# A change to a kernel

A Trainium2 kernel in raw Bass. Each change is traced through the code before it is run; then its result is given, and at the end why.

## The inputs

From the reference program:

~~~python
D_MODEL = 1024
BATCH = 1
SEQ = 256
DEPTH = 1
N_MEM = 256
MIX_WIDTH = D_MODEL
ML_HEADS = 4
ML_WIDTH = MIX_WIDTH // 2
ML_HEAD_DIM = ML_WIDTH // ML_HEADS
ML_CHUNK = 64
ML_CONV = 4
SWA_HEAD_DIM = 64
SWA_WIDTH = MIX_WIDTH - ML_WIDTH
SWA_HEADS = SWA_WIDTH // SWA_HEAD_DIM
SWA_KV_HEADS = SWA_HEADS // 4
SWA_GROUP = SWA_HEADS // SWA_KV_HEADS
SWA_KV_WIDTH = SWA_KV_HEADS * SWA_HEAD_DIM
WINDOW = 128
BLOCK = 128
REL_BUCKETS = 32
REL_MAX_DIST = 128
XA_HEADS = 4
XA_HEAD_DIM = D_MODEL // XA_HEADS
D_FF = 256 * ((8 * D_MODEL // 3 + 255) // 256)
FFN_CONV = 3
ALPHA = (2.0 * DEPTH) ** 0.25
BETA = (8.0 * DEPTH) ** -0.25
EPS = 1e-5
IN_SPLITS = (2 * ML_WIDTH, 3 * ML_WIDTH, 4 * ML_WIDTH, 4 * ML_WIDTH + ML_HEADS, 4 * ML_WIDTH + 2 * ML_HEADS, 4 * ML_WIDTH + 2 * ML_HEADS + SWA_WIDTH, 4 * ML_WIDTH + 2 * ML_HEADS + SWA_WIDTH + SWA_KV_WIDTH)
N_IN = IN_SPLITS[-1] + SWA_KV_WIDTH
f32 = jnp.float32
SC_WIDTH = D_MODEL // 4
SC_GROUPS = 4
SC_KERNEL = 3
def setup_inputs(seed=0):
    out = dict(first_inputs(seed))
    for name, value in second_inputs(seed + 1).items():
        if name != "x":
            out[name + "_2"] = value
    return out
def setup_inputs(seed=0):
    import zlib
    import numpy as np
    out = dict(_drawn_inputs(seed))
    spreads = {}
    factors = {'ml_conv_b': 8.0,
     'ml_i_bias': 42.468,
     'ml_norm_g': 4.99,
     'swa_sinks': 8.0,
     'ffn_conv_b': 5.156,
     'ssm_conv_b_2': 8.0,
     'ssm_d_2': 4.127,
     'ssm_norm_w_2': 5.217}
    for name, (base, spread) in spreads.items():
        noise = np.random.default_rng([zlib.crc32(name.encode()), seed]).standard_normal(out[name].shape)
        drawn = base * np.exp(spread * noise) if base else spread * noise
        out[name] = __import__('jax').numpy.asarray(drawn.astype(out[name].dtype))
    for name, factor in factors.items():
        out[name] = (out[name] * factor).astype(out[name].dtype)
    return out
~~~

## The kernel

This version passes the check below. Parts that the changes do not touch are left out, as marked.

~~~python
from contextlib import ExitStack
import numpy as np
import concourse.bass as bass
from concourse import mybir
F32 = mybir.dt.float32
F32R = mybir.dt.float32r
ALU = mybir.AluOpType
ACT = mybir.ActivationFunctionType
AX = mybir.AxisListType.X
T = 256
ALPHA = 2.0 ** 0.25
LN_EPS = 1e-5
RMS_EPS = 1e-6
# ... lines 14 to 18 left out
VEC = {}
# ... lines 20 to 31 left out
CON = {"ident": 0, "mneg": 128, "mstrict": 256, "tri": 384, "ones": 512, "o128": 640, "o256": 768,
       "o1024": 896}
NC_ = 897
class Queue:
    def __init__(self, sem):
        self.sem, self.n, self.todo, self.seen = sem, 0, [], {}
    def wait(self, *tokens):
        need = {}
        for t in tokens:
            if t is not None:
                k = id(t[0])
                if t[1] > self.seen.get(k, 0) and t[1] > need.get(k, (None, 0))[1]:
                    need[k] = t
        for k, (sem, v) in need.items():
            self.seen[k] = v
            self.todo.append(lambda e, s=sem, v=v: e.wait_ge(s, v))
    def do(self, fn, *tokens, inc=True):
        self.wait(*tokens)
# ... lines 50 to 53 left out
        self.todo.append(lambda e: fn(e).then_inc(self.sem, 1))
        return (self.sem, self.n)
    def now(self):
        return (self.sem, self.n)
class Bank:
    def __init__(self, ap):
        self.ap, self.free, self.held = ap, [], False
class Banks:
    def __init__(self, banks):
        self.banks, self.i = banks, 0
    def get(self):
        while True:
            b = self.banks[self.i % len(self.banks)]
            self.i += 1
            if not b.held:
                return b
def build(nc, A, out):
    with ExitStack() as ctx:
        def sb(name, cols, dt=F32):
# ... lines 73 to 75 left out
        PE, AC, DV, SP, GP = (Queue(sem(n)) for n in ("s_pe", "s_act", "s_dve", "s_sp", "s_pool"))
        con = sb("con", NC_)
# ... lines 78 to 81 left out
        X = sb("X", 2048)[:, :].rearrange("p (k t) -> p k t", t=T)
        INH = sb("INH", 2048, F32R)[:, :].rearrange("p (k t) -> p k t", t=T)
        INL = sb("INL", 2048, F32R)[:, :].rearrange("p (k t) -> p k t", t=T)
        HIH = sb("HIH", 22 * T, F32R)[:, :].rearrange("p (k t) -> p k t", t=T)
        HIL = sb("HIL", 22 * T, F32R)[:, :].rearrange("p (k t) -> p k t", t=T)
        SQ = sb("SQ", 1024)[:, :].rearrange("p (a n) -> p a n", a=2)
# ... lines 88 to 90 left out
        SMALL = sb("small", 448)
        CB = sb("cb", 1024)
        bk = [Bank(ctx.enter_context(nc.psum_tensor(f"ps{i}", [128, 512], F32))[:, :]) for i in range(8)]
        lin, att = Banks(bk[0:3]), Banks(bk[3:8])
        ROWS = [SQ[:, i // 2, (i % 2) * T:(i % 2 + 1) * T] for i in range(4)] + [st[:, i, :] for i in range(3)]
# ... lines 96 to 103 left out
        def C(name, n=128, p=128):
            return con[0:p, CON[name]:CON[name] + n]
        def V(name, i=0, n=1, p=128):
            return vec[0:p, VEC[name] + i:VEC[name] + i + n]
        def act(o, i, f, *w, **kw):
            return AC.do(lambda e: e.activation(o, i, f, **kw), *w)
        def tt(o, a, b, op, *w):
            return DV.do(lambda e: e.tensor_tensor(o, a, b, op), *w)
        def ts(o, a, s1, s2, op0, op1, *w):
            if op1 is None:
                return DV.do(lambda e: e.tensor_scalar(o, a, s1, None, op0), *w)
            return DV.do(lambda e: e.tensor_scalar(o, a, s1, s2, op0, op1), *w)
        def stt(o, a, s, b, op0, op1, *w):
            return DV.do(lambda e: e.scalar_tensor_tensor(out=o, in0=a, scalar=s, in1=b, op0=op0, op1=op1), *w)
        def copy(o, i, *w):
            return DV.do(lambda e: e.tensor_copy(o, i), *w)
        def recip(o, i, *w):
            return DV.do(lambda e: e.reciprocal(o, i), *w)
        def rstd(o, v, eps, *w):
            t = ts(o, v, eps, None, ALU.add, None, *w)
            return t, recip(o, o, act(o, o, ACT.Sqrt, t))
        def mm(o, l, r, *w, start=True, stop=True, inc=False):
            return PE.do(lambda e: e.matmul(o, l, r, start=start, stop=stop, skip_group_check=True), *w, inc=inc)
        def tr(o, i, ident, *w, inc=False):
            return PE.do(lambda e: e.transpose(o, i, ident), *w, inc=inc)
        nsem = [0]
        def dma(o, i, *w, s=None, q=None):
# ... lines 131 to 134 left out
            q.wait(*w)
            q.todo.append(lambda e: e.dma_start(o, i).then_inc(s, 16))
# ... lines 137 to 150 left out
        def add(key, w, c0, kt, mod=0, spread=False):
# ... lines 152 to 237 left out
        used = [0]
# ... lines 239 to 243 left out
        def load():
# ... lines 245 to 247 left out
            if plan[i][3] is None:
                rval[s] += 16
                dma(raw[:, s * 1024:(s + 1) * 1024], plan[i][1], *rfree[s], s=rsem[s])
            for ps, ks, cs, src in plan[i][1] if plan[i][3] is not None else ():
                rval[s] += 16
                dma(rawv(s)[ps, ks, cs], src, *rfree[s], s=rsem[s])
# ... lines 254 to 257 left out
        t_vec = dma(vec[:, :], A["vecs"])
        t_con = dma(con[:, :], A["consts"])
        t_cb = dma(CB[:, :], bass.AP(tensor=A["c"].tensor, offset=0, ap=[[0, 128], [1, 1024]]))
        MOD = SMALL[:, 168:424]
        GM = MOD[:, 72:104]
        t_sc = None
        hooks = []
        def mod_step(g, w, t):
# ... lines 266 to 275 stand in the diff
            i = staged[0]
            if i >= len(plan):
                return
            while loaded[0] <= min(i, len(plan) - 1):
                load()
            staged[0] += 1
            key, _, n, kind = plan[i]
            s, t = where[i]
            if kind is None:
                rfree[s] = [mod_step(key[1], raw[:, s * 1024:(s + 1) * 1024], t)]
                return
            src = rawv(s)[:, 0:n, :]
            if kind:
                h = nhl[0] % NHL
                nhl[0] += 1
                hi, lo, fr = hlv(hir, h)[:, 0:n, :], hlv(lor, h)[:, 0:n, :], hfree[h]
                assert fr is not None, "its last reader is not issued yet"
                hfree[h] = None
            else:
                h = None
                hi, lo, fr = HIH[:, key[1]:key[1] + n, :], HIL[:, key[1]:key[1] + n, :], []
            if kind == "pairs":
                for j in range(2):
                    sv = src.rearrange("p k (g j d) -> p k g j d", g=2, j=2)[:, :, :, j, :]
                    hv, lv = (x[:, :, 128 * j:128 * j + 128].rearrange("p k (g d) -> p k g d", g=2) for x in (hi, lo))
                    a = act(hv, sv, ACT.Copy, t, *fr)
                    b = tt(lv, sv, hv.bitcast(F32), ALU.subtract, t, a, *fr)
            else:
                a = act(hi, src, ACT.Copy, t, *fr)
                b = tt(lo, src, hi.bitcast(F32), ALU.subtract, t, a, *fr)
            rfree[s] = [a, b]
            where[i] = (h, a, b)
        def take(key, k0):
            while plan[used[0]][3] is None:
                used[0] += 1
            i = used[0]
            assert plan[i][0] == (key, k0), (plan[i][0], key, k0)
            used[0] += 1
            while staged[0] <= i:
                stage()
            n = sum(1 for p in plan[i + 1:staged[0]] if p[3] is not None)
            while n < AHEAD and staged[0] < len(plan) and (not plan[staged[0]][3] or hfree[nhl[0] % NHL] is not None):
                n += plan[staged[0]][3] is not None
# ... lines 319 to 324 left out
        class Inp:
            def __init__(self, hi, lo):
                self.hi, self.lo, self.tok, self.free = hi, lo, {}, []
            def put(self, k, n, src, *w):
                a = act(self.hi[:, k:k + n, :], src, ACT.Copy, *w, *self.free)
                b = tt(self.lo[:, k:k + n, :], src, self.hi[:, k:k + n, :].bitcast(F32), ALU.subtract,
                       a, *w, *self.free)
                for j in range(k, k + n):
                    self.tok[j] = (a, b)
                return b
        def three(o, lh, ll, rh, rl, start, stop):
            mm(o, lh, rh, start=start, stop=False)
            mm(o, lh, rl, start=False, stop=False)
            return PE.do(lambda e: e.matmul(o, ll, rh, start=False, stop=stop, skip_group_check=True), inc=stop)
# ... lines 339 to 346 left out
        def linears_g(keys, kt, x, outs=None):
            bs = [lin.get() for _ in keys]
            default = lambda p: [(p[:, 0:256], "f", lambda w, k: w[:, k, 0:128]),
                                 (p[:, 256:512], "f", lambda w, k: w[:, k, 128:256])]
            oo = [(outs or default)(b.ap) for b in bs]
            first = [True] * len(keys)
            done = [None] * len(keys)
            for b in bs:
# ... lines 355 to 365 stand in the diff
                            if kind == "f":
                                cv = rest[0]
                                done[c] = three(o, cv(hi, k), cv(lo, k), x.hi[:, kk, :], x.lo[:, kk, :], first[c], last)
                            else:
                                tk = slice(rest[0] * 128, rest[0] * 128 + 128)
                                cv = rest[1]
                                done[c] = three(o, x.hi[:, kk, tk], x.lo[:, kk, tk], cv(hi, k), cv(lo, k), first[c], last)
                            first[c] = False
                        if k == n - 1:
                            if not last:
                                fn = PE.todo.pop()
                                hfree[h] = [PE.do(fn)]
                            else:
                                hfree[h] = [done[c]]
                if k0 + HALF < kt:
                    yield
            return list(zip(bs, done))
# ... lines 383 to 387 left out
        def wide2(ap):
            return ap.rearrange("p (b t) -> p b t", t=T)
        xin = Inp(INH, INL)
        for t, (k, n) in zip(t_xs, ((0, 2), (2, 2), (4, 4))):
            xin.put(k, n, X[:, k:k + n, :], t)
            if k == 0:
                stage()
        def split(name, *w):
            src, hi, lo = vec[:, VEC[name]:VEC[name] + 64], HIH[:, 20, 0:64], HIL[:, 20, 0:64]
            a = act(hi, src, ACT.Copy, t_vec, *w)
            b = tt(lo, src, hi.bitcast(F32), ALU.subtract, a, *w)
            return (*(v.rearrange("p (k c) -> p k c", c=8) for v in (hi, lo)), (a, b))
        def conv2(o, ps, K, wname, bname, nb, i, *w):
            wv = lambda j, b: V(wname, j * nb + i + b)
            t = [None, None]
            for b in range(2):
                p = ps[:, b * T:(b + 1) * T]
                t[b] = act(o[:, b, :], p, ACT.Identity, *w, scale=wv(K - 1, b), bias=V(bname, i + b))
# ... lines 406 to 418 left out
        SQT = fat(4)
        SKV = fat(2)
# ... lines 421 to 424 left out
        def bias_table():
# ... lines 426 to 436 left out
            ts_ = []
            for h in range(8):
                src = bass.AP(tensor=sv.tensor, offset=h * 128 * 384 + 127, ap=[[383, 128], [1, 256]])
# ... lines 440 to 447 left out
        for c in range(4):
# ... lines 449 to 456 left out
            if c == 1:
                g = lin.get()
                PE.wait(*g.free, *tw)
# ... lines 460 to 474 left out
                Mx, FM = ab, fg
                t10 = DV.do(lambda e: e.tensor_tensor_scan(Mx, U, U, 0.0, ALU.max, ALU.max), t9)
                t_fm = tt(FM, Fc, Mx, ALU.add, t10)
# ... lines 478 to 488 left out
        def projections():
            def o_gate(c):
                b, t = yield from linear_g(("o", c), 8, xin)
                got["o", c] = act(OG[:, 2 * c:2 * c + 2, :], wide2(b.ap), ACT.Sigmoid, t)
# ... lines 493 to 499 left out
            got["skv"] = copy(SKV.rearrange("p a t -> p (a t)"), b.ap, t)
            b.free = [got["skv"]]
            yield
            for c in range(2):
                b, t = yield from linear_g(("sq", c), 8, xin)
                got["sq"] = copy(SQT[:, 2 * c:2 * c + 2, :], wide2(b.ap), t)
# ... lines 506 to 512 left out
            for c in range(4):
                b, t = yield from linear_g(("kv", c), 8, mem)
                b.free = [act(KC[:, 2 * c:2 * c + 2, :], wide2(b.ap), ACT.Copy, t)]
                t_kc.append(b.free[0])
                yield
            for c in range(4):
                b, t = yield from linear_g(("kv", 4 + c), 8, mem, lambda p: [
                    (p[:, 256 * m:256 * m + 256], "t", m, lambda w, k: w[:, k, :]) for m in range(2)])
                b.free = [act(VC[:, :, 256 * c:256 * c + 256], wide2(b.ap), ACT.Copy, t)]
                t_kc.append(b.free[0])
                yield
        at[0] = tmp0
        def ml_arena():
            return fa(3).rearrange("p (h n) -> p h n", h=2), fat(2), fat(2)
        ml_arenas = [ml_arena() for _ in range(2)]
        b = att.get()
        PE.wait(t9, t_con, *b.free)
# ... lines 530 to 560 stand in the diff
                t = mm(b0.ap[:, h * T:(h + 1) * T], QK[:, 4 + h0 + h, 0:128], QK[:, h0 + h, :], inc=h == 1)
            PE.wait(*b1.free)
            for h in range(2):
                tb = mm(b1.ap[:, h * 128:(h + 1) * 128], QK[:, 4 + h0 + h, 128:256], QK[:, h0 + h, 128:256], inc=h == 1)
            t = stt(AR[:, :, 0:256], wide2(b0.ap), 128 ** -0.5, AR[:, :, 0:256], ALU.mult, ALU.mult, t, tw)
            b0.free = [t]
            tS = stt(AR[:, :, 256:384], b1.ap[:, 0:256].rearrange("p (h n) -> p h n", h=2), 128 ** -0.5,
                     AR[:, :, 256:384], ALU.mult, ALU.mult, tb)
            b1.free = [tS]
# ... lines 570 to 602 stand in the diff
            yield 1
        def swa(gg, at0, fr, bo):
            at[0] = at0
            LG = fa(6).rearrange("p (j n) -> p j n", j=4)
            PT = fa(6).rearrange("p (x j q) -> p x j q", x=3, j=4)
            SM = SMALL[:, 8 + 80 * gg:40 + 80 * gg]
            mx, nm, rs, es = (SM[:, 8 * i:8 * i + 8].rearrange("p (n j) -> p n j", n=2) for i in range(4))
            P = slice(64 * gg, 64 * gg + 64)
            b0 = att.get()
            PE.wait(*b0.free, got["sq"], got["skv"])
            for j in range(4):
                t0 = mm(b0.ap[:, j * 128:(j + 1) * 128], SQT[P, j, 0:128], SKV[P, 0, 0:128], inc=j == 3)
            tl = stt(LG[:, :, 0:128], b0.ap.rearrange("p (j n) -> p j n", j=4), 0.125, BI[:, 4 * gg:4 * gg + 4, 128:256],
                     ALU.mult, ALU.add, t0, *t_bi, *fr)
            b0.free = [tl]
            for jj in range(2):
                b1 = att.get()
                PE.wait(*b1.free)
                for j in range(2):
                    t1_ = mm(b1.ap[:, j * 256:(j + 1) * 256], SQT[P, 2 * jj + j, 128:256], SKV[P, 0, 0:256], inc=j == 1)
                tl = stt(LG[:, 2 * jj:2 * jj + 2, 128:384], wide2(b1.ap), 0.125, BI[:, 4 * gg + 2 * jj:4 * gg + 2 * jj + 2, :],
# ... lines 624 to 631 left out
            tn_ = ts(nm, mx, -1.0, None, ALU.mult, None, ta_)
            for n in range(2):
                te = tt(es[:, n, :], sk, nm[:, n, :], ALU.add, tn_)
            for n in range(2):
                for j in range(4):
                    v = LG[:, j, 0:128] if n == 0 else LG[:, j, 128:384]
                    tx = act(v, v, ACT.Exp, tn_, te, bias=nm[:, n, j:j + 1], accum_out=rs[:, n, j:j + 1])
                if n == 0:
                    yield 1
            te = act(es, es, ACT.Exp)
# ... lines 642 to 649 left out
            for x in range(3):
                bt = att.get()
                PE.wait(*bt.free, tpr)
# ... lines 653 to 657 left out
            PE.wait(tpt, *bo[0].free, *bo[1].free)
# ... lines 659 to 662 left out
        def swa_end(bo):
            for n in range(2):
                tq = copy(SQT[:, :, n * 128:(n + 1) * 128], bo[n].ap.rearrange("p (j q) -> p j q", j=4), got["att", 0], got["att", 1])
# ... lines 666 to 678 left out
        fr = [PE.now(), DV.now(), AC.now()]
# ... lines 680 to 687 left out
        def resid(c, b, t, alpha=ALPHA):
            xc = X[:, 2 * c:2 * c + 2, :]
            t = stt(xc, xc, alpha, wide2(b.ap), ALU.mult, ALU.add, t, t_x)
# ... lines 691 to 696 left out
        DG = st[:, 2:4, :].rearrange("p a (m n) -> p a m n", m=2)
        SN = SMALL[:, 424:436]
        o1024 = con[:, CON["o1024"]:CON["o1024"] + 1]
        def preload(fn):
            act(SN[0:1, 11:12], con[0:1, CON["ones"]:CON["ones"] + 1], fn, t_con)
        def part(a, q, i, *w):
            b, n = stb["b"].ap, stb["n"]
            for which, v in ((0, a), (1, q)):
                if v is None:
                    continue
                PE.wait(w[which])
                for m in range(2):
                    col = (2 * which + m) * n + i
                    t = mm(b[:, col:col + 1], v[:, m * 128:(m + 1) * 128], o1024, inc=m == 1)
            return t
        def open_stats(n):
            stb["b"], stb["n"] = att.get(), n
            PE.wait(t_con, *stb["b"].free)
        def stats(c, src, t, mean):
            sq = SQ[:, int(c > 0), :].rearrange("p (b t) -> p b t", t=T)
            q = act(sq, src, ACT.Square, t, *sqf[int(c > 0)])
            if c == 0:
                stb["q"], stb["m"] = q, t
                return q
            if c < 3:
                stb["q"] = tt(SQ[:, 0, :], SQ[:, 0, :], SQ[:, 1, :], ALU.add, q, stb["q"])
                sqf[1] = [stb["q"]]
                if mean:
                    prev = X[:, 0:2, :] if c == 1 else XS_SUM
                    stb["m"] = tt(XS_SUM, prev, src, ALU.add, t, stb["m"], *sumf[0])
                if c == 2:
                    tq = tt(SQ[:, 0, 0:T], SQ[:, 0, 0:T], SQ[:, 0, T:2 * T], ALU.add, stb["q"])
                    tm = tt(st[:, 0, :], st[:, 0, :], st[:, 1, :], ALU.add, stb["m"]) if mean else None
# ... lines 730 to 736 stand in the diff
            tq = tt(SQ[:, 1, 0:T], SQ[:, 1, 0:T], SQ[:, 1, T:2 * T], ALU.add, q)
            t = part(st[:, 1, :] if mean else None, SQ[:, 1, 0:T], 1, tm, tq)
            sqf[1] = [t]
            sumf[0] = [t]
            return t
        def spread(v, i):
            dg = DG[:, i, :, :]
            t = tt(dg, C("ident").unsqueeze(1).to_broadcast([128, 2, 128]), v.unsqueeze(2).to_broadcast([128, 2, 128]),
                   ALU.mult, DV.now(), t_con, *dgf[i])
            b = att.get()
            t = mm(b.ap[:, 0:T], C("ones"), dg.rearrange("p m n -> p (m n)"), t, *b.free, inc=True)
# ... lines 748 to 750 left out
        def finish(mean, eps, t):
            b, n = stb["b"], stb["n"]
            bm = None
# ... lines 754 to 757 left out
            if mean:
                a = tt(SN[:, 8:10], SN[:, 0:2], SN[:, 0:2], ALU.mult, a)
                a = stt(SN[:, 2:4], SN[:, 2:4], eps, SN[:, 8:10], ALU.add, ALU.subtract, a)
                a = ts(SN[:, 2:4], SN[:, 2:4], eps, None, ALU.max, None, a)
            else:
                a = ts(SN[:, 2:4], SN[:, 2:4], eps, None, ALU.add, None, a)
            q = act(SN[:, 4:6], SN[:, 2:4], ACT.Sqrt, a)
            if mean:
                bm = spread(SN[:, 0:2], 0)
            recip(SN[:, 6:8], SN[:, 4:6], q)
            return bm, spread(SN[:, 6:8], 1)
# ... lines 769 to 783 stand in the diff
                    inp.tok[k + i] = (h, x)
                if dfree is not None:
                    dfree[k // 2 % 2] = [x]
                return x
            for k, n in UNITS:
                d = dst(k, n)
                a = src(k, n)
                fr = dfree[k // 2 % 2] if dfree is not None else []
                if bm is not None:
                    t = tt(d, a, over(bm[0].ap[:, 0:T], n), ALU.subtract, bm[1], *w, *fr)
# ... lines 794 to 800 stand in the diff
                        h = act(inp.hi[:, k + i, :], d[:, i, :], ACT.Identity, t, t_vec, *inp.free,
                                scale=gcol(k + i), bias=bcol(k + i))
                else:
                    h = square(k, n, d, t)
                if inp is None:
# ... lines 806 to 816 stand in the diff
            return apply(bm, br, xs, xs, lambda k: V(gn, k), lambda k: V(bn, k), inp, square=square)
        for c in range(4):
            b, t = linear(("wout", c), 8, mix)
            t = resid(c, b, t)
            t = stats(c, X[:, 2 * c:2 * c + 2, :], t, True)
        x1 = Inp(INH, INL)
        x1.free = [PE.now()]
# ... lines 824 to 828 left out
        SX = SMALL[:, 40:168]
        ph = [PE.now(), DV.now(), AC.now()]
        tqc = []
        two = linears([("xq", 0), ("xq", 1)], 8, x1)
        for c in range(4):
            b, t = two[c] if c < 2 else linear(("xq", c), 8, x1)
            tqc.append(copy(QC[:, 2 * c:2 * c + 2, :], wide2(b.ap), t, *ph))
            b.free = [tqc[-1]]
        oc = Inp(INH, INL)
        oc.free = [PE.now()]
        OCF = fat(8)
        def xattn():
# ... lines 841 to 844 left out
            for i in range(6):
                if i < 4:
                    h = i
                    b = att.get()
                    PE.wait(*b.free, tqc[h], *t_kc)
                    for n in range(2):
                        for d in range(2):
                            t = mm(b.ap[:, n * T:(n + 1) * T], QC[:, 2 * h + d, n * 128:(n + 1) * 128], KC[:, 2 * h + d, :],
                                   start=d == 0, stop=d == 1, inc=(n == 1 and d == 1))
                    mxx, nmx, rsx = (SX[:, 32 * h + 2 * k:32 * h + 2 * k + 2] for k in range(3))
                    t = DV.do(lambda e, b=b, mxx=mxx: e.tensor_reduce(mxx, wide2(b.ap), AX, ALU.max), t, *ph)
                    t = ts(nmx, mxx, -0.0625, None, ALU.mult, None, t)
                    for n in range(2):
                        te = act(PX[:, h % 2, n, :], b.ap[:, n * T:(n + 1) * T], ACT.Exp, t, *pf[h % 2], *ph, scale=0.0625,
                                 bias=nmx[:, n:n + 1], accum_out=rsx[:, n:n + 1])
# ... lines 860 to 864 left out
                if 1 <= i < 5:
                    h = i - 1
                    b = att.get()
                    PE.wait(*b.free, lg[h])
# ... lines 869 to 875 left out
                if i >= 2:
                    h = i - 2
                    b = att.get()
                    PE.wait(*b.free, pr[h])
# ... lines 880 to 895 left out
        x2.free = [PE.now()]
# ... lines 897 to 903 left out
        hid.free = [PE.now()]
# ... lines 905 to 908 left out
        def hid_put(c, t):
            gfree[c % NG] = [hid.put(2 * c, 2, GA[c % NG], t)]
# ... lines 911 to 923 left out
        for c in range(4):
            b, t = linear(("down", c), 22, hid)
            t = resid(c, b, t)
            t = stats(c, X[:, 2 * c:2 * c + 2, :], t, True)
        sqp = {}
        def square3(k, n, d, t):
            b = k // 2 % 2
            s_ = SQ[:, b, (k % 2) * T:(k % 2 + n) * T].rearrange("p (b t) -> p b t", t=T)
            for i in range(n):
                h = act(s_[:, i, :], d[:, i, :], ACT.Square, t, *sqf[b], scale=V("ln3_g", k + i), bias=V("ln3_b", k + i))
# ... lines 934 to 940 left out
        t_x3 = layer_norm("ln3_g", "ln3_b", None, t, square3)
        at[0] = 0
        ph = [PE.now(), DV.now(), AC.now()]
        def mod_bias(a, b):
            return tt(MOD[:, a:b], MOD[:, a:b], V("mod_b", a, b - a), ALU.add, DV.now())
        t_gm = stt(GM[:, 0:8], MOD[:, 8:16], 1.0, V("g_pre_mix", n=8), ALU.add, ALU.mult, mod_bias(0, 16))
        HB = fat(4)
        hb_free = [[], []]
# ... lines 949 to 955 stand in the diff
        at[0] = base2 = 0
        Z = fat(4)
        Q2, K2 = fat(2), fat(2)
        V2 = fa(2).rearrange("p (m c) -> p m c", m=2)
        XS = fat(4)
        BCT = fat(2)
# ... lines 962 to 965 left out
        def ev(name, dst, func=None, got=None):
            b, t = got or linear((name, 2), 8, h1)
            if func is not None:
                t = act(dst, wide2(b.ap), func, t)
            else:
                t = copy(dst, wide2(b.ap), t)
            b.free = [t]
            return t
        wh, wl, tw = split("w_dt", PE.now())
# ... lines 975 to 977 left out
        bdt = lin.get()
        PE.wait(*bdt.free, *tw)
        for k in range(8):
            tdt = three(bdt.ap[0:8, 0:T], wh[:, k, :], wl[:, k, :], h1.hi[:, k, :], h1.lo[:, k, :], k == 0, k == 7)
        b, t = linear(("v", 2), 8, h1, lambda p: [
            (p[:, 256 * m:256 * m + 256], "t", m, lambda w, k: w[:, k, :]) for m in range(2)])
        t_v2 = copy(V2, wide2(b.ap), t)
        b.free = [t_v2]
        dt, aa, ee, uu, ac, nac, one = (v[0:8, :] for v in ROWS)
        t = ts(dt, bdt.ap[0:8, 0:T], V("dtb", p=8), None, ALU.add, None, tdt)
        bdt.free = [t]
        t = act(aa, dt, ACT.Abs, t)
        t = act(ee, aa, ACT.Exp, t, scale=-1.0)
        ta = ts(uu, ee, 1.0, None, ALU.add, None, t)
        tl = act(aa, uu, ACT.Ln, ta)
        tb = stt(ee, uu, -1.0, ee, ALU.add, ALU.subtract, ta)
        tb2 = recip(uu, uu, tb, tl)
        tb3 = tt(ee, ee, uu, ALU.mult, tb2)
        t = tt(aa, aa, ee, ALU.subtract, tb3, tl)
        t = stt(dt, dt, 0.0, aa, ALU.max, ALU.add, t)
        t_dt = t
        an = ROWS[3][0:8, 0:1]
        tA = act(an, V("alog", p=8), ACT.Exp, tb3, t_dt)
        t = ts(aa, dt, an, -1.0, ALU.mult, ALU.mult, tA, t_dt)
        to = DV.do(lambda e: e.memset(one, 1.0))
        t_ac = DV.do(lambda e: e.tensor_tensor_scan(ac, one, aa, 0.0, ALU.mult, ALU.add), t, to)
        t_nac = ts(nac, ac, -1.0, None, ALU.mult, None, t_ac)
        t_xs = []
        silu = None
        for i, (n, dst) in enumerate((("xs0", XS[:, 0:2, :]), ("xs1", XS[:, 2:4, :]), ("bc", BCT))):
            b, t = linear((n, 2), 8, h1)
            tc = conv2(dst, b.ap, 4, "ssm_conv_w", "ssm_conv_b", 6, 2 * i, t)
            b.free = tc
            if silu:
                t_xs.append(silu())
            silu = lambda dst=dst, tc=tc: act(dst, dst, ACT.Silu, *tc)
            if i == 1:
                DC = MOD[:, 128:160].rearrange("p (x m h) -> p x m h", x=2, m=2)
                b = att.get()
                PE.wait(*b.free, t_nac, t_dt)
                for x, src in enumerate((dt, nac)):
                    for m in range(2):
                        t = tr(b.ap[:, 16 * x + 8 * m:16 * x + 8 * m + 8], src[:, m * 128:(m + 1) * 128], con[0:8, 0:8], inc=(x == 1 and m == 1))
                t_dc = copy(MOD[:, 128:160], b.ap[:, 0:32], t)
# ... lines 1022 to 1026 left out
        t = copy(SCC, wide2(b.ap), t)
        b.free = [t]
        t_xs.append(silu())
        b, t2_ = linear(("scx", 2), 8, h1)
        t = tt(SCC, SCC, wide2(b.ap), ALU.mult, t, t2_)
        b.free = [t]
# ... lines 1033 to 1041 left out
        b.free = [t]
# ... lines 1043 to 1046 left out
        GLS = fat(16)
        t_gl = {}
        t_br = {}
        def gates():
            def gate(c):
                b, t = yield from linear_g(("gl", c), 8, h1)
                dst = GLS[:, 2 * c:2 * c + 2, :] if c < 8 else GLC[:, 2 * c - 16:2 * c - 14, :]
                t_gl[c] = act(dst, wide2(b.ap), ACT.Sigmoid, t, *ph)
                b.free = [t_gl[c]]
                yield
            def branch(key, c, x, g):
                b, t = yield from linear_g((key, c), 2, x)
                dst = GLS[:, 2 * g:2 * g + 2, :]
                t_br[g] = tt(dst, dst, wide2(b.ap), ALU.mult, t, t_gl[g])
# ... lines 1061 to 1077 left out
        GLC = fat(8)
        def sbreak():
            fr = []
            ms = C("mstrict").unsqueeze(1).to_broadcast([128, 2, 128])
            for hp in range(2):
                b0 = [att.get(), att.get()]
                for h in range(2):
                    P = slice(64 * h, 64 * h + 64)
                    PE.wait(*b0[h].free, t_q2, t_k2)
                    mm(b0[h].ap[:, 0:256], K2[P, hp, 0:128], Q2[P, hp, :])
                    t = mm(b0[h].ap[:, 256:384], K2[P, hp, 128:256], Q2[P, hp, 128:256], inc=True)
                    tz = ts(ZT[:, h, :], b0[h].ap[:, 0:384], 0.125, None, ALU.mult, None, t, *fr)
# ... lines 1090 to 1102 stand in the diff
                mm(r3, C("tri"), LM[:, :, 0:256], start=True, stop=False)
                t = mm(r3[:, :, 128:256], C("ones"), LM[:, :, 256:384], start=False, stop=True, inc=True)
                s3 = bs.ap[:, 0:256].rearrange("p (h n) -> p h n", h=2)
                t2_ = mm(s3, C("tri"), LM[:, :, 256:384], *bs.free, inc=True)
                t = tt(ZT[:, :, 0:256], ZT[:, :, 0:256], r3, ALU.add, t, tz)
                br.free = [t]
                t = tt(ZT[:, :, 256:384], ZT[:, :, 256:384], s3, ALU.add, t2_)
                bs.free = [t]
                t = act(ZT, ZT, ACT.Exp, t)
# ... lines 1112 to 1114 left out
                bo = att.get()
                PE.wait(*bo.free, t, t_v2)
                for h in range(2):
                    P = slice(64 * h, 64 * h + 64)
                    cs = slice(hp * 128 + 64 * h, hp * 128 + 64 * h + 64)
                    mm(bo.ap[P, 0:256], V2[:, 0, cs], ZT[:, h, 0:256], start=True, stop=False)
                    t = mm(bo.ap[P, 128:256], V2[:, 1, cs], ZT[:, h, 256:384], start=False, stop=True, inc=h == 1)
                t = copy(Q2[:, hp, :], bo.ap[:, 0:256], t)
                bo.free = [t]
                yb.put(hp, 1, Q2[:, hp:hp + 1, :], t)
                fr = [t]
                yield 1
        def ssm():
            ARs = FA[:, sc_at * 256:(sc_at + 3) * 256].rearrange("p (h n) -> p h n", h=2)
            CBS = fa(2)[:, 0:384]
            for m in range(2):
                b = att.get()
                PE.wait(*b.free, *t_xs)
                for k in range(4):
                    t = tr(b.ap[:, k * 128:(k + 1) * 128], XS[:, k, m * 128:(m + 1) * 128], C("ident"), inc=k == 3)
                t_xd = tt(XD[:, m, :].rearrange("p (h d) -> p h d", h=8), b.ap.rearrange("p (h d) -> p h d", h=8),
                          MOD[:, 128 + 8 * m:136 + 8 * m].unsqueeze(2).to_broadcast([128, 8, 64]), ALU.mult, t, t_dc)
                b.free = [t_xd]
            yield 1
            fr = [t_ya]
            fc = []
            mn = C("mneg").unsqueeze(1).to_broadcast([128, 2, 128])
            for gi in range(2):
                P = slice(64 * gi, 64 * gi + 64)
                b = att.get()
                PE.wait(*b.free)
# ... lines 1146 to 1149 left out
                for hp in range(2):
                    h0 = 4 * gi + 2 * hp
                    b = att.get()
                    PE.wait(*b.free, t_ac)
# ... lines 1154 to 1160 left out
                    for h in range(2):
                        act(ARs[:, h, 0:256], ARs[:, h, 0:256], ACT.Exp, t, t_dc, bias=MOD[:, 144 + h0 + h:145 + h0 + h])
                        te = act(ARs[:, h, 256:384], ARs[:, h, 256:384], ACT.Exp, bias=MOD[:, 152 + h0 + h:153 + h0 + h])
                    t = tt(ARs, ARs, CBS.unsqueeze(1).to_broadcast([128, 2, 384]), ALU.mult, te, t_cb)
                    yield 2
                    bo = att.get()
                    PE.wait(*bo.free, t, t_xd)
                    for h in range(2):
                        P2_ = slice(64 * h, 64 * h + 64)
                        cs = slice((h0 + h) * 64, (h0 + h) * 64 + 64)
                        mm(bo.ap[P2_, 0:256], XD[:, 0, cs], ARs[:, h, 0:256], start=True, stop=False)
                        to_ = mm(bo.ap[P2_, 128:256], XD[:, 1, cs], ARs[:, h, 256:384], start=False, stop=True, inc=h == 1)
                    fr = [to_]
                    kb = h0 // 2
                    t = stt(XS[:, kb, :], XS[:, kb, :], V("ssm_d", kb), bo.ap[:, 0:256], ALU.mult, ALU.add, to_)
# ... lines 1176 to 1179 left out
                y2 = XS[:, 2 * gi:2 * gi + 2, :]
                tq = act(Z[:, 2 * gi:2 * gi + 2, :], y2, ACT.Square, t)
                yield 2
                b = att.get()
                PE.wait(*b.free, tq)
                for k in range(2):
                    t = mm(b.ap[:, 0:256], C("o256"), Z[:, 2 * gi + k, :], start=k == 0, stop=k == 1, inc=k == 1)
                t0, t = rstd(Z[:, 2 * gi, :], b.ap[:, 0:256], RMS_EPS, t)
                b.free = [t0]
                for k in range(2):
                    t2_ = stt(XS[:, 2 * gi + k, :], XS[:, 2 * gi + k, :], V("ssm_norm_w", 2 * gi + k), Z[:, 2 * gi, :],
                              ALU.mult, ALU.mult, t)
                yc.put(2 * gi, 2, y2, t2_)
# ... lines 1193 to 1196 left out
            pass
        at[0] = tmp3
        mg = Inp(HIH[:, 8:16, :], HIL[:, 8:16, :])
        for c in range(4):
            SGC = GLC[:, 2 * c:2 * c + 2, :]
            b, t = linear(("yc", c), 4, yc)
# ... lines 1203 to 1228 stand in the diff
                    h = act(s_, X[:, 2 * c:2 * c + 2, :], ACT.Square, a2, *sqf[c % 2])
                    if c == 0:
                        open_stats(8)
                    for i in range(2):
                        sqp["t"] = part(None, s_[:, i, :], 2 * c + i, None, h)
                    sqf[c % 2] = [sqp["t"]]
                if last:
                    outs[-1] = dma(out.rearrange("(k p) t -> p k t", p=128)[:, 2 * c:2 * c + 2, :], X[:, 2 * c:2 * c + 2, :], a2)
            return outs
        t_md = mod_bias(16, 40)
        stt(GM[:, 8:16], MOD[:, 32:40], 1.0, V("g_pre_ffn", n=8), ALU.add, ALU.mult, t_md)
        t_gm = tt(GM[:, 16:24], MOD[:, 16:24], V("g_post_mix", n=8), ALU.mult, t_md)
        o = post("wo", 8, mg, 16, mof, False)
        h2 = Inp(INH, INL)
# ... lines 1243 to 1249 stand in the diff
        gfree = [[DV.now(), AC.now()] for _ in range(NG)]
        hd = Inp(HIH, HIL)
        hd.free = [PE.now()]
        two = linears([("fi", 0), ("fi", 11)], 8, h2)
        for c in range(11):
            s = c % NG
            b, t = linear(("fi", c), 8, h2) if c else two[0]
            tg = act(GT[s], wide2(b.ap), ACT.Silu, t, *gfree[s])
            b.free = [tg]
            if c:
                gfree[(c - 1) % NG] = [hd.put(2 * c - 2, 2, GT[(c - 1) % NG], tm_)]
            b, t = linear(("fi", 11 + c), 8, h2) if c else two[1]
            tm_ = tt(GT[s], GT[s], wide2(b.ap), ALU.mult, t, tg)
            b.free = [tm_]
        hd.put(20, 2, GT[10 % NG], tm_)
        mof = [DV.now(), AC.now()]
        t_gm = tt(GM[:, 24:32], MOD[:, 40:48], V("g_post_ffn", n=8), ALU.mult, mod_bias(40, 48))
        o = post("fo", 22, hd, 24, mof, True)
        SP.wait(*o)
        assert used[0] == len(plan)
# ... lines 1270 to 1283 left out
        def _(e):
            for f in AC.todo:
# ... lines 1286 to 1313 left out
def _vecs(a):
    v = np.zeros((128, NV), np.float32)
    def cols(name, x):
# ... lines 1317 to 1356 left out
~~~

## The check

Each version is built for the chip and then run in the instruction-level simulator with its race detector on. The run must end, and the outputs must be finite and agree with the reference within bounds. A version can fail by a data race, a semaphore race, a deadlock, NaN or inf, wrong values, a read of memory that it has not written, or a refusal by the build. The simulator fills memory that was never written with NaN and refuses most reads of bytes that still belong to an earlier tile.

## Change 1, to the kernel above

~~~diff
--- before.py
+++ after.py
@@ -266,10 +266,11 @@
             col = MOD[:, g:g + 1]
             return DV.do(lambda e: e.scalar_tensor_tensor(out=w, in0=w, scalar=1.0, in1=CB[:, :], op0=ALU.mult,
                                                           op1=ALU.mult, accum_out=col), t, t_sc)
+        tiles = [0]
         def soon(n, fn):
-            hooks.append((used[0] + n, fn))
+            hooks.append((tiles[0] + n, fn))
         def run_hooks():
-            for h in [h for h in hooks if used[0] >= h[0]]:
+            for h in [h for h in hooks if tiles[0] >= h[0]]:
                 hooks.remove(h)
                 h[1]()
         def stage():
@@ -355,11 +356,12 @@
                 PE.wait(*b.free)
             for k0 in range(0, kt, HALF):
                 n = min(HALF, kt - k0)
-                run_hooks()
                 ws = [weights(key, k0) for key in keys]
                 for k in range(n):
                     kk = k0 + k
                     last = kk == kt - 1
+                    tiles[0] += 1
+                    run_hooks()
                     for c, (h, hi, lo, ta, tb) in enumerate(ws):
                         PE.wait(ta, tb, *x.tok[kk])
                         for o, kind, *rest in oo[c]:
@@ -530,31 +532,36 @@
         for m in range(2):
             t = tr(b.ap[:, 4 * m:4 * m + 4], U[:, m * 128:m * 128 + 128], con[0:4, 0:4], inc=(m == 1))
         t_uc = copy(UC, b.ap[:, 0:8].rearrange("p (m h) -> p m h", m=2), t)
-        b.free = [t_uc]
+        PE.wait(t_fm)
+        for m in range(2):
+            t = tr(b.ap[:, 8 + 4 * m:12 + 4 * m], FM[:, m * 128:m * 128 + 128], con[0:4, 0:4], inc=(m == 1))
+        EC = SMALL[:, 152:160].rearrange("p (h m) -> p h m", m=2)
+        t_em = act(EC, b.ap[:, 8:16].rearrange("p (m h) -> p h m", m=2), ACT.Exp, t, scale=-1.0)
+        b.free = [t_uc, t_em]
+        def across(cols, dg, *w):
+            t = tt(dg.rearrange("p h (m n) -> p (h m) n", m=2), C("ident").unsqueeze(1).to_broadcast([128, 4, 128]),
+                   cols.unsqueeze(2).to_broadcast([128, 4, 128]), ALU.mult, *w)
+            b = att.get()
+            return b, mm(b.ap, C("ones"), dg.rearrange("p h t -> p (h t)"), t, *b.free, inc=True)
         def mlstm(hp):
             AR, EM, DN = ml_arenas[hp]
             fr = t_bi
             h0 = 2 * hp
-            bm, bf = att.get(), att.get()
+            bm = att.get()
             PE.wait(*bm.free, t10)
             for h in range(2):
                 tm = mm(bm.ap[:, h * T:(h + 1) * T], con[0:4, h0 + h:h0 + h + 1].to_broadcast([4, 128]), Mx, inc=h == 1)
-            PE.wait(*bf.free, t_fm)
-            for h in range(2):
-                tf = mm(bf.ap[:, h * T:(h + 1) * T], con[0:4, h0 + h:h0 + h + 1].to_broadcast([4, 128]), FM, inc=h == 1)
             m3 = wide2(bm.ap)
             mn = C("mneg").unsqueeze(1).to_broadcast([128, 2, 128])
             a1 = tt(AR[:, :, 0:128], m3[:, :, 0:128], mn, ALU.add, tm, *fr)
             a2 = tt(AR[:, :, 256:384], m3[:, :, 128:256], mn, ALU.add)
             a3 = copy(AR[:, :, 128:256], m3[:, :, 128:256])
             bm.free = [a3]
-            t_em = act(EM, wide2(bf.ap), ACT.Exp, tf, *fr, scale=-1.0)
-            bf.free = [t_em]
             tw = None
             for h in range(2):
                 act(AR[:, h, 0:256], AR[:, h, 0:256], ACT.Exp, a3, t_uc, *fr, scale=-1.0, bias=UC[:, 0, h0 + h:h0 + h + 1])
                 tw = act(AR[:, h, 256:384], AR[:, h, 256:384], ACT.Exp, scale=-1.0, bias=UC[:, 1, h0 + h:h0 + h + 1])
-            yield 2
+            yield 1
             b0, b1 = att.get(), att.get()
             PE.wait(*t_qk.values(), *b0.free)
             for h in range(2):
@@ -570,33 +577,50 @@
             yield 1
             bd, bn = att.get(), att.get()
             PE.wait(tS, t_v, *bd.free)
-            d3, n3 = wide2(bd.ap), wide2(bn.ap)
-            mm(d3, C("ones"), AR[:, :, 0:256], start=True, stop=False)
-            td = mm(d3[:, :, 128:256], C("ones"), AR[:, :, 256:384], start=False, stop=True, inc=True)
+            n3 = wide2(bn.ap)
+            one = con[:, CON["ones"]:CON["ones"] + 1]
+            for h in range(2):
+                for m, blocks in enumerate(((0,), (1, 2))):
+                    for i in blocks:
+                        td = mm(bd.ap[:, 2 * h + m:2 * h + m + 1], AR[:, h, i * 128:(i + 1) * 128], one,
+                                start=i < 2, stop=i != 1, inc=h == 1 and i == 2)
             PE.wait(*bn.free)
             for h in range(2):
                 cs = slice((h0 + h) * 128, (h0 + h + 1) * 128)
                 mm(n3[:, h, :], VM[:, 0, cs], AR[:, h, 0:256], start=True, stop=False)
                 tn = mm(n3[:, h, 128:256], VM[:, 1, cs], AR[:, h, 256:384], start=False, stop=True, inc=h == 1)
-            t = act(DN, d3, ACT.Abs, td, *fr)
+            dc = SMALL[:, 128 + 4 * hp:132 + 4 * hp]
+            t = act(dc, bd.ap[:, 0:4], ACT.Abs, td)
             bd.free = [t]
-            t = tt(DN, DN, EM, ALU.max, t, t_em)
-            t = recip(DN, DN, t)
-            tH = tt(EM, n3, DN, ALU.mult, t, tn)
-            bn.free = [tH]
-            yield 2
+            t = tt(dc, dc, EC[:, h0:h0 + 2, :].rearrange("p h m -> p (h m)"), ALU.max, t, t_em)
+            t = recip(dc, dc, t)
+            th = act(EM, n3, ACT.Copy, tn, *fr)
+            bn.free = [th]
+            bd, td = across(dc, DN, t, *fr)
+            yield 1
+            tH = tt(EM, EM, wide2(bd.ap), ALU.mult, td, th)
+            bd.free = [tH]
+            yield 1
             bu = att.get()
             H2 = EM.rearrange("p h t -> p (h t)")
             t = mm(bu.ap, C("o128"), H2, tH, *bu.free, inc=True)
             tc = tt(H2, H2, bu.ap, ALU.subtract, t)
             bu.free = [tc]
-            tq = act(DN, EM, ACT.Square, tc)
+            tq = act(DN, EM, ACT.Square, tc, td)
             yield 1
             bv = att.get()
-            t = mm(bv.ap, C("o128"), DN.rearrange("p h t -> p (h t)"), tq, *bv.free, inc=True)
-            t0, t = rstd(DN, wide2(bv.ap), LN_EPS, t)
+            PE.wait(tq, *bv.free)
+            for h in range(2):
+                for m in range(2):
+                    t = mm(bv.ap[:, 2 * h + m:2 * h + m + 1], DN[:, h, m * 128:(m + 1) * 128],
+                           con[:, CON["o128"]:CON["o128"] + 1], inc=h == 1 and m == 1)
+            vc = SMALL[:, 136 + 4 * hp:140 + 4 * hp]
+            t0, t = rstd(vc, bv.ap[:, 0:4], LN_EPS, t)
             bv.free = [t0]
-            t = tt(EM, EM, DN, ALU.mult, t)
+            bv, t = across(vc, DN, t)
+            yield 1
+            t = tt(EM, EM, wide2(bv.ap), ALU.mult, t)
+            bv.free = [t]
             for h in range(2):
                 to = stt(OG[:, h0 + h, :], EM[:, h, :], V("ml_norm_g", h0 + h), OG[:, h0 + h, :], ALU.mult, ALU.mult, t, got["o", hp])
             tp = mix.put(h0, 2, OG[:, h0:h0 + 2, :], to)
@@ -730,7 +754,7 @@
                     def early():
                         open_stats(2)
                         sqf[0] = sumf[0] = [part(st[:, 0, :] if mean else None, SQ[:, 0, 0:T], 0, tm, tq)]
-                    soon(1, early)
+                    soon(6, early)
                     preload(ACT.Sqrt)
                 return tq if c == 2 else stb["q"]
             tm = tt(st[:, 1, :], src[:, 0, :], src[:, 1, :], ALU.add, t) if mean else None
@@ -769,15 +793,19 @@
         UNITS = ((0, 1), (1, 1), (2, 2), (4, 2), (6, 2))
         def over(ap, n):
             return ap.unsqueeze(1).to_broadcast([128, n, T])
-        def apply(bm, br, src, dst, gcol, bcol, inp, *w, dfree=None, square=None):
+        def apply(bm, br, src, dst, gcol, bcol, inp, *w, dfree=None, square=None, ready=None):
             br, tr_ = br
-            pend, last, held = None, None, []
+            pend, held, fin = None, [], {}
             def tail(u, a, h):
                 k, n = u
                 d = dst(k, n)
                 for i in range(n):
-                    x = ts(d[:, i, :], d[:, i, :], gcol(k + i), bcol(k + i), ALU.mult, ALU.add, a, t_vec, h)
+                    if k == 0:
+                        x = ts(d[:, i, :], d[:, i, :], gcol(k + i), bcol(k + i), ALU.mult, ALU.add, a, t_vec, h)
+                    else:
+                        x = act(d[:, i, :], d[:, i, :], ACT.Identity, a, t_vec, scale=gcol(k + i), bias=bcol(k + i))
                 if inp is None:
+                    fin.update({k + i: x for i in range(n)})
                     return x
                 x = tt(inp.lo[:, k:k + n, :], d, inp.hi[:, k:k + n, :].bitcast(F32), ALU.subtract, x, h, *inp.free)
                 for i in range(n):
@@ -794,7 +822,7 @@
                     bm[0].free = [t]
                     t = tt(d, d, over(br.ap[:, 0:T], n), ALU.mult, tr_, t)
                 else:
-                    t = tt(d, a, over(br.ap[:, 0:T], n), ALU.mult, tr_, *w, *fr)
+                    t = tt(d, a, over(br.ap[:, 0:T], n), ALU.mult, tr_, *w, *(ready[k + i] for i in range(n)), *fr)
                 br.free = [t]
                 if inp is not None:
                     for i in range(n):
@@ -806,11 +834,11 @@
                     held.append(((k, n), t, h))
                     continue
                 if pend:
-                    last = tail(*pend)
+                    tail(*pend)
                 pend = ((k, n), t, h)
             for p in held:
-                last = tail(*p)
-            return last if inp is None else tail(*pend)
+                tail(*p)
+            return fin if inp is None else tail(*pend)
         def layer_norm(gn, bn, inp, t, square=None):
             bm, br = finish(True, LN_EPS, t)
             xs = lambda k, n: X[:, k:k + n, :]
@@ -949,7 +977,7 @@
         def pre_norm(gi, si, inp, t):
             _, br = finish(False, RMS_EPS, t)
             apply(None, br, lambda k, n: X[:, k:k + n, :], lambda k, n: HB[:, k % 4:k % 4 + n, :],
-                  lambda k: GM[:, gi + k:gi + k + 1], lambda k: MOD[:, si + k:si + k + 1], inp, t_gm, t_x3, dfree=hb_free)
+                  lambda k: GM[:, gi + k:gi + k + 1], lambda k: MOD[:, si + k:si + k + 1], inp, t_gm, dfree=hb_free, ready=t_x3)
         h1 = Inp(INH, INL)
         h1.free = [PE.now()]
         pre_norm(0, 0, h1, sqp["t"])
@@ -1090,13 +1118,14 @@
                     b0[h].free = [tz]
                 ta = act(LK, ZT, ACT.Abs, tz, *fr)
                 t = act(LK, LK, ACT.Exp, ta, scale=-1.0)
+                yield 1
                 t = act(LK, LK, ACT.Ln, t, bias=1.0)
                 t = stt(LK, ZT, 0.0, LK, ALU.max, ALU.add, t)
                 tlm = ts(LM[:, :, 128:256], LK[:, :, 128:256], -1.0, None, ALU.mult, None, t, *fr)
                 tlm = stt(LM[:, :, 0:128], LK[:, :, 0:128], -1.0, ms, ALU.mult, ALU.mult)
                 tlm = stt(LM[:, :, 256:384], LK[:, :, 256:384], -1.0, ms, ALU.mult, ALU.mult)
                 tz = tt(ZT, ZT, LK, ALU.subtract, t)
-                yield 2
+                yield 1
                 br, bs = att.get(), att.get()
                 r3 = wide2(br.ap)
                 PE.wait(*br.free, tlm)
@@ -1203,26 +1232,29 @@
             t = tt(SGC, SGC, wide2(b.ap), ALU.mult, t, t_gl[8 + c])
             b.free = [t]
             t = tt(SGC, GLS[:, 2 * c:2 * c + 2, :], SGC, ALU.add, t, t_br[c])
-            mg.put(2 * c, 2, SGC, t)
+            if c:
+                mg.put(*done)
+            done = (2 * c, 2, SGC, t)
+        mg.put(*done)
         at[0] = base2
         MO = fat(8)
         mof = [PE.now(), DV.now(), AC.now()]
         def post(key, kt, inp, gi, waits, last):
             for c in range(4):
                 b, t = linear((key, c), kt, inp)
-                t = copy(MO[:, 2 * c:2 * c + 2, :], wide2(b.ap), t, *waits)
-                b.free = [t]
-                ts_ = stats(c, MO[:, 2 * c:2 * c + 2, :], t, False)
+                for i in range(2):
+                    k = 2 * c + i
+                    tm_ = act(MO[:, k, :], b.ap[:, i * T:(i + 1) * T], ACT.Copy, t, t_gm, *waits, scale=GM[:, gi + k:gi + k + 1])
+                ts_ = stats(c, wide2(b.ap), t, False)
+                b.free = [AC.now()]
             _, (br, t) = finish(False, RMS_EPS, ts_)
             outs = []
-            sqn = {}
             for c in range(4):
                 m2 = MO[:, 2 * c:2 * c + 2, :]
-                a = tt(m2, m2, over(br.ap[:, 0:T], 2), ALU.mult, t)
+                a = tt(m2, m2, over(br.ap[:, 0:T], 2), ALU.mult, t, tm_)
                 br.free = [a]
-                for b_ in range(2):
-                    k = 2 * c + b_
-                    a2 = stt(X[:, k, :], MO[:, k, :], GM[:, gi + k:gi + k + 1], X[:, k, :], ALU.mult, ALU.add, a, t_gm)
+                xc = X[:, 2 * c:2 * c + 2, :]
+                a2 = tt(xc, m2, xc, ALU.add, a)
                 outs.append(a2)
                 if not last:
                     s_ = SQ[:, c % 2, :].rearrange("p (b t) -> p b t", t=T)
@@ -1243,7 +1275,7 @@
         h2.free = [PE.now()]
         HB = MO[:, 0:4, :]
         hb_free[:] = [[DV.now()]] * 2
-        t_x3 = o[-1]
+        t_x3 = {k: o[k // 2] for k in range(8)}
         pre_norm(8, 24, h2, sqp["t"])
         at[0] = base2 + 8
         GT = [fat(2) for _ in range(NG)]
~~~

### Trace

1. The hunks in order.
   - Hooks count `tiles[0]` instead of `used[0]`, and `run_hooks()` moves into the k loop.
   - The prologue adds two transposes of FM into columns 8:16 of the UC bank, `EC` in SMALL 152:160, and `across`.
   - `mlstm` drops `bf`, takes column sums in `bd`, keeps `dc` at SMALL 128:136 and `vc` at 136:144, and has new yields.
   - `soon(1, early)` becomes `soon(6, early)`.
   - `apply`/`tail` moves the affine to ACT for k>0 and returns the dict `fin`; `ready` is new.
   - `pre_norm` passes `ready=t_x3`.
   - `sbreak` splits `yield 2`.
   - `mg.put` is delayed by one trip.
   - `post` evacuates on ACT with a GM scale and takes stats from PSUM.
   - The second `t_x3` becomes a dict.

2. Hooks. With `tiles[0]`=N when `stats(2)` registers, `early` fires at tile N+6. The next linear has 8 tiles ("wout", "wo") or 22 ("down", "fo"), so `open_stats(2)` runs before `stats(3)` calls `part`. Could a hook fall between a matmul and its `PE.todo.pop()`? The pop follows `three` inside the same c trip and hooks run at the head of the next k, so no.

3. Column sums in `mlstm`.
   - For each h: m=0 uses block 0 with start and stop; m=1 uses block 1 with start, then block 2 without.
   - Block 2 follows its own start directly, so a later `start` that clears the bank's bits finds finished sums. The Trainium skill's PSUM page says first_mm clears bits, not data.
   - Blocks 1 and 2 both cover t 128..255, which matches the old `d3[:, :, 128:256]` accumulation.
   - `inc` falls on h=1, i=2, the last issue, so `td` covers all six.

4. `across`. `dg[p,(h m),n] = ident[p,n]*cols[p,hm]`; ones times that gives cols[n,hm] at column 256h+128m+n, which is the t order. The column order 2h+m agrees with `bd`, `bv` and `EC[:, h0:h0+2, :]`. The operands are fp32 and the output is 512 columns, one bank. DN's later overwrite by Square waits `td`, its PE reader; the second `across` on DN waits the recip, which follows the `bv` matmuls through `rstd`. EM's first write `th` waits `tn` and `fr`, as the old first write waited `fr`.

5. Can a bank be lost across a yield? `bd` and `bv` from `across` are unread at a yield, with stale `free`. The pool has five banks. If the two `mlstm` run in lockstep, the other takes three at most before the read (i+3, i+4, i), which misses i+2. The printed background `projections` uses `lin`. The driver's lines are left out, so nothing further follows. Yield sums before `got["o", hp]` are 6 before and 6 after.

6. SMALL. `swa` uses 8:40 and 88:120; MOD starts at 168; SX 40:168 comes later, behind `ph`. The new 128:144 and 152:160 meet no printed live owner.

7. `tail` on ACT. Does the in-place `act(d, d)` overtake the earlier ACT read of d? The skill gives ScalarE strict FIFO, and the operands are the same bytes; but its Bass page says same-engine waits are often required, so this is likely, not shown. With `inp`, the closing `tt` waits the last ACT token, so its own token covers all. Without it, `fin` holds a token for each of 0..7, the (0,1) unit being DVE, and `ready[k+i]` reads each one. Likely closed.

8. `post`. ACT writes MO after `waits` and `t_gm`; Square reads the same bank on ACT; `b.free=[AC.now()]` covers both reads. `a` waits the final `tm_`, which covers the earlier ones by count. The product (x·g)·r + X equals the old one. The second `t_x3` maps k to `o[k//2]`, and `o` has four entries. `mg.put` receives distinct SGC slices and is flushed before `mof`.

9. The prologue bank, line by line.
   - PE: two transposes into `b.ap[:, 0:8]`, the second incrementing.
   - DVE: `t_uc = copy(UC, b.ap[:, 0:8]..., t)` waits that increment and reads the bank.
   - PE: `PE.wait(t_fm)`, then two transposes into `b.ap[:, 8:12]` and `[12:16]` of the same bank, all partitions.
   - ACT: `t_em` reads 8:16 after them.

   Does anything place the second pair after the DVE copy? The wait is on `t_fm`, a DVE token issued in the earlier c==1 block, hence lower on the DVE counter than `t_uc`. No printed line makes PE wait `t_uc`; `b.free = [t_uc, t_em]` serves only the next user of the bank.

10. The timing of step 9. PE's first pair waits only `t9`. Once the first pair has ended and `t_fm` is complete, both PE's second pair and DVE's copy can be free to go, subject to left-out DVE lines between. If those lines delay the copy, PE simply runs earlier, and the two stay unordered. The PSUM page says a TensorE write and a VectorE read of one bank × quadrant at the same time raise PSUM_COLLISION even at disjoint columns, and advises guarding by bank rather than by address. The columns differ (0:8 against 8:16), but the bank and the quadrants are the same.

11. A second pair in that bank: ACT's `t_em` read against DVE's `t_uc` read is also unordered, since ACT waits only PE. It follows from the same missing wait.

12. Ranking. Arithmetic, shapes, token coverage and hooks close on the printed lines. The remaining fault is the unordered PE write beside the DVE read in the UC bank, which happens once, early, whatever the inputs. Its bytes do not overlap, so the values would come out right if the detector looked only at bytes; at bank granularity it is reported as a conflict. The forecast is a data race of the PSUM bank kind, with a real chance of a pass.

Verdict before the run: it fails with a data race (chance of passing: 42 in 100).

### Result

The version failed with a data race.

~~~text
PsumBankConflict: PSUM bank conflict (core 0): DVE READ(ps4) and the earlier PE WRITE(ps4) both use PSUM bank 4, partitions 0-31, and nothing orders them: the earlier instruction is PE instruction #341 and engine DVE is only synchronized with PE instructions through #339.
Prior Instruction I-1328 :  PE Matmult out=[dt.float32@ps4_set+12:[[512, 128], [1, 4]]] in=[dt.float32@con_set:[[897, 4], [1, 4]], dt.float32@SQ_set+384:[[1024, 4], [1, 128]]] start_tensor_calc=True stop_tensor_calc=True is_transpose=True tile_size=(32, 128) tile_position=(0, 0)  update:S[s_pe]++1
Current Instruction I-9601 : DVE TensorCopy wait:S[s_pe]>=22 out=[dt.float32@small_set:[[448, 128], [1, 8]]] in=[dt.float32@ps4_set:[[512, 128], [1, 8]]]  update:S[s_dve]++1
~~~

## Trying a fix

Step 9 found it: PE #341, the transpose of FM to `ps4_set+12`, shares bank 4 with the DVE `t_uc` copy, which is synchronized with PE only through #339. PE must wait `t_uc` before the second pair; that also orders step 11's ACT read.

~~~diff
--- before.py
+++ after.py
@@ -533,5 +533,5 @@
             t = tr(b.ap[:, 4 * m:4 * m + 4], U[:, m * 128:m * 128 + 128], con[0:4, 0:4], inc=(m == 1))
         t_uc = copy(UC, b.ap[:, 0:8].rearrange("p (m h) -> p m h", m=2), t)
-        PE.wait(t_fm)
+        PE.wait(t_fm, t_uc)
         for m in range(2):
             t = tr(b.ap[:, 8 + 4 * m:12 + 4 * m], FM[:, m * 128:m * 128 + 128], con[0:4, 0:4], inc=(m == 1))
~~~

The second pair now starts after the copy has read the bank, and `t_em` follows that pair, so both conflicts close. The copy waits only the first pair, already issued, so no cycle arises. The remaining risk is a second fault: the banks that `across` leaves unread over a yield with stale `free`, under a left-out driver that may interleave `swa` or hold banks. That keeps the estimate well below certainty. Chance of passing: 77 in 100.

The patched version passed the check.

The pass confirms the cause, and the patch cures it. `PE.wait` keeps the higher DVE token, here `t_uc`, so `t_fm` becomes redundant. Given up is the overlap of the copy with the FM transposes and with the PE work queued behind them. The forecast's risk about interleaved `swa` and held banks rested on left-out lines; this run shows no such fault. No other printed place needs mending. The patched version was not run on a chip.

## Why change 1 failed

The PSUM page of the Trainium skill gives the rule: two engines on one bank × quadrant need a semaphore between them, even at disjoint columns. Before the change this bank had one pair of transposes, one reader and `b.free = [t_uc]`, so the copy's wait and the next user's wait sufficed. By that page the overlap can raise `PSUM_COLLISION` and return wrong data on a chip if the two accesses meet in time.

The trace in hindsight. The verdict was right, and steps 9 and 10 decided it. Step 11's ACT read against the DVE read is a genuine second unordered pair, which the message does not name. In the patched version ACT waits the second pair and that pair waits `t_uc`, so the same wait orders both.

Step 12's doubt, whether the detector looks "only at bytes", is settled: it works by bank and partitions. Step 5 rested on the left-out driver of the generators, and step 10 allowed for left-out DVE lines. Step 10's "PE's first pair waits only `t9`" is inexact: the printed line is `PE.wait(t9, t_con, *b.free)`. Neither of the other tokens can be the later `t_uc`, so its conclusion stands.

To carry over. When a change adds an access to a PSUM bank, check that any two accesses by different engines to one bank and quadrant are ordered, by a wait or a chain of waits, even at disjoint columns and even when both are reads; a wait on an older token of the other engine does not do it.
